# A change to a kernel

A Trainium2 kernel in Tile for eight cores. Each change is traced through the code before it is run; then its result is given, and at the end why.

## The inputs

From the reference program:

~~~python
D_MODEL = 2048
BATCH = 1
SEQ = 512
DEPTH = 1
CHUNK = 64
Q_BLOCK = 128
SSM_WIDTH = 1024
SSM_GROUP = 16
SSM_GROUPS = SSM_WIDTH // SSM_GROUP
SSM_STATE = 64
ATTN_WIDTH = 1024
N_HEADS = 8
HEAD_DIM = ATTN_WIDTH // N_HEADS // 2
V_DIM = 2 * HEAD_DIM
IN_WIDTH = SSM_WIDTH + 3 * ATTN_WIDTH + 2 * D_MODEL
_FF_RAW = -(-8 * D_MODEL // 3)
D_FF = -(-_FF_RAW // 256) * 256
N_BUCKETS = 32
MAX_DISTANCE = 128
RMS_EPS = 1e-6
SUBLN_EPS = 1e-5
kernel_name = "hybrid_s5_diffattn_gated_block"
~~~

The reference program's inputs, by name, type and shape, before any split over the cores:

~~~text
x: bfloat16 [1, 512, 2048]
norm1_w: bfloat16 [1, 2048]
w_in: bfloat16 [1, 2048, 8192]
lam_re: bfloat16 [1, 64, 64]
lam_im: bfloat16 [1, 64, 64]
log_step: bfloat16 [1, 64]
ssm_b_re: bfloat16 [1, 64, 64, 16]
ssm_b_im: bfloat16 [1, 64, 64, 16]
ssm_c_re: bfloat16 [1, 64, 16, 64]
ssm_c_im: bfloat16 [1, 64, 16, 64]
ssm_d: bfloat16 [1, 1024]
w_glu: bfloat16 [1, 1024, 1024]
b_glu: bfloat16 [1, 1024]
q_norm_w: bfloat16 [1, 64]
k_norm_w: bfloat16 [1, 64]
lambda_q1: bfloat16 [1, 64]
lambda_k1: bfloat16 [1, 64]
lambda_q2: bfloat16 [1, 64]
lambda_k2: bfloat16 [1, 64]
subln_w: bfloat16 [1, 128]
w_proj_ssm: bfloat16 [1, 1024, 2048]
w_proj_attn: bfloat16 [1, 1024, 2048]
w_out: bfloat16 [1, 2048, 2048]
rel_bias: bfloat16 [32, 8]
norm2_w: bfloat16 [1, 2048]
w_ffn_gate: bfloat16 [1, 2048, 5632]
w_ffn_up: bfloat16 [1, 2048, 5632]
w_ffn_down: bfloat16 [1, 5632, 2048]
~~~

## The kernel

This version passes the check below. Parts that the changes do not touch are left out, as marked.

~~~python
import math
import ml_dtypes
import numpy as np
import concourse.bass as bass
from concourse import mybir
AF = mybir.ActivationFunctionType
ALU = mybir.AluOpType
AX = mybir.AxisListType
BF = mybir.dt.bfloat16
F32 = mybir.dt.float32
FH = mybir.dt.float16
GROUPS = [list(range(8))]
ALL = ("core_a", "core_b", "hbm")
MAGIC = float(1.5 * 2**23)
TWO_PI = 6.2831845
LAMBDA_INIT = 0.2
def input_shard_spec():
    return {
# ... lines 19 to 31 left out
        "rel_bias": (None, ALL),
# ... lines 33 to 36 left out
def _bucket(rel):
# ... lines 38 to 42 left out
    return ret + min(15, 8 + int(math.floor(math.log(n / 8) / math.log(16) * 8 + 1e-9)))
def _consts():
# ... lines 45 to 50 left out
    oh = np.zeros((32, 640), np.float32)
    for r in range(639):
        oh[_bucket(r - 511), r] = 1.0
    return c.astype(ml_dtypes.bfloat16), oh.astype(ml_dtypes.bfloat16)
def kernel(tc, ins, outs):
    nc = tc.nc
    V, S, G, T, SP = nc.vector, nc.scalar, nc.gpsimd, nc.tensor, nc.sync
    cnp, ohnp = _consts()
    cst_d = nc.inline_tensor(cnp, name="cst_tab")
    oh_d = nc.inline_tensor(ohnp, name="oh_tab")
    bias_d = nc.dram_tensor("bias_row", [1, 640], BF)
    pid_sp = SP.partition_id()
    ET = mybir.EngineType
    with (
        tc.sbuf_pool(name="wts", bufs=1) as wp,
        tc.sbuf_pool(name="mid", bufs=1) as mp,
        tc.psum_pool(name="ps", bufs=1) as pp,
    ):
        def mm(name, shape=(128, 512), dt=F32):
            return pp.tile(list(shape), dt, name=name, tag="mm", bufs=3)
        def pair(name, shape=(128, 2, 512), dt=F32):
            return pp.tile(list(shape), dt, name=name, tag="pair", bufs=2)
        def tp(name, shape=(128, 1024), dt=BF):
            return pp.tile(list(shape), dt, name=name, tag="tp", bufs=1)
        def W(shape, name, dt=BF):
            return wp.tile(list(shape), dt, name=name)
        def M(shape, name, dt=BF):
# ... lines 78 to 80 left out
        Wf = [W([128, 4, 1408], f"Wf{q}") for q in range(4)]
        early_cm = tc.sbuf_pool(name="early", bufs=1)
        ep = early_cm.__enter__()
        def E(shape, name, dt=BF, **kw):
            return ep.tile(list(shape), dt, name=name, **kw)
        def E8(shape, name, dt=BF):
            return ep.tile(list(shape), dt, name=name, tag="b8k", bufs=3)
        def E4(shape, name, dt=BF):
            return ep.tile(list(shape), dt, name=name, tag="b4k", bufs=1)
        def E2(shape, name, dt=F32):
            return ep.tile(list(shape), dt, name=name, tag="b2k", bufs=10)
        def E1(shape, name, dt=F32):
            return ep.tile(list(shape), dt, name=name, tag="b1k", bufs=8)
        tgate = E([128, 4, 512], "tgate")
        start_cm = tc.manual_schedule(engines={ET.SP, ET.Pool, ET.DVE, ET.Activation, ET.PE})
        start_cm.__enter__()
        xs = [E8([128, 2, 2048], f"xs{n}") for n in range(2)]
        xs = [xs[n // 2][:, n % 2] for n in range(4)]
        xv = ins["x"][0].rearrange("(n p) d -> p n d", p=128)
# ... lines 100 to 110 stand in the diff
        jvec = cst[:, 384:389]
        flipb = cst[:, 392:520]
        lam2 = E([128, 2, 4], "lam2")
        lst = E([128, 4], "lst")
        bin_ = E([128, 2, 4, 16], "bin_")
# ... lines 116 to 131 stand in the diff
        qkw = E([128, 2], "qkw")
        sublw = E([128, 1], "sublw")
        w2 = W([128, 2], "w2")
        xo = E2([128, 4, 256], "xo", BF)
        win = ins["w_in"][0]
        Wu = E4([128, 16, 128], "Wu")
        Wqkv = E([128, 16, 384], "Wqkv")
        Wgt = [E([128, 16, 256], f"Wgt{g}") for g in range(2)]
        Wgl = W([128, 8, 128], "Wgl")
        Wpa = W([128, 8, 256], "Wpa")
        Wps = W([128, 8, 256], "Wps")
        Wo = W([128, 16, 256], "Wo")
        def wcols(c0, n):
            return win[:, bass.ds(pid_sp * n + c0, n)].rearrange("(k p) c -> p k c", p=128)
# ... lines 146 to 151 stand in the diff
            col(qkw[d * 64:d * 64 + 64, 0:1], "q_norm_w")
        SP.dma_start(out=Wqkv[:, :, 128:256], in_=wcols(2048, 128))
        for d in range(2):
            col(qkw[d * 64:d * 64 + 64, 1:2], "k_norm_w")
        SP.dma_start(out=Wqkv[:, :, 256:384], in_=wcols(3072, 128))
        SP.dma_start(out=Wgt[0][:], in_=wcols(4096, 256))
        for i, nm in enumerate(("lambda_q1", "lambda_k1", "lambda_q2", "lambda_k2")):
            SP.dma_start(out=lam4[:, i], in_=ins[nm][0].partition_broadcast(128))
        SP.dma_start(out=Wgt[1][:], in_=wcols(6144, 256))
        col(sublw[:], "subln_w")
        col(bglu[:], "b_glu")
        SP.dma_start(out=w2[:], in_=ins["norm2_w"][0][bass.ds(pid_sp * 256, 256)].rearrange("(m p) -> p m", p=128))
        SP.dma_start(out=xo[:], in_=ins["x"][0][:, bass.ds(pid_sp * 256, 256)].rearrange("(n p) c -> p n c", p=128))
        SP.dma_start(out=Wgl[:], in_=ins["w_glu"][0].rearrange("(k p) c -> p k c", p=128))
        SP.dma_start(out=Wpa[:], in_=ins["w_proj_attn"][0].rearrange("(k p) c -> p k c", p=128))
        SP.dma_start(out=Wps[:], in_=ins["w_proj_ssm"][0].rearrange("(k p) c -> p k c", p=128))
        SP.dma_start(out=Wo[:], in_=ins["w_out"][0].rearrange("(k p) c -> p k c", p=128))
        def after(d, mark):
            if mark is not None:
                tc.add_manual_dep(d.ins, mark.ins.name, mybir.DependencyInfo(mybir.DependencyClass.Sync, mybir.DependencyReason.DATA), reason="load behind the exchange")
        def wf_load(q, part, mark=None):
            src = [ins[nm][0].rearrange("(k p) c -> p k c", p=128)[:, q * 4:q * 4 + 4] for nm in ("w_ffn_gate", "w_ffn_up")]
            if part == 0:
                after(SP.dma_start(out=Wf[q][:, :, 0:704], in_=src[0]), mark)
            else:
                after(SP.dma_start(out=Wf[q][:, :, 704:768], in_=src[1][:, :, 640:704]), mark)
                after(SP.dma_start(out=Wf[q][:, :, 768:1408], in_=src[1][:, :, 0:640]), mark)
        for q in range(2):
            for part in range(2):
                wf_load(q, part)
        onesf = W([128, 128], "onesf", F32)
        nhalf = W([128, 20], "nhalf", F32)
        w1f = W([128, 16], "w1f", F32)
# ... lines 185 to 191 stand in the diff
            junk = E2([128, 1024], f"junk{n}", BF)
            junk2 = E2([128, 1024], f"junkv{n}", BF)
# ... lines 194 to 222 stand in the diff
        Bj = E2([128, 4, 2, 4, 2, 16], "Bj", BF)
        Cj = E2([128, 4, 2, 4, 2, 16], "Cj", BF)
        Ck = E([128, 2, 4, 2, 16], "Ck")
        rho = E2([128, 4, 128], "rho", F32)
# ... lines 227 to 261 stand in the diff
        G.tensor_tensor(xx, lr, dt_, ALU.mult)
        G.tensor_tensor(ph, li, dt_, ALU.mult)
# ... lines 264 to 270 stand in the diff
        G.tensor_tensor(jx[:], xx.unsqueeze(2).to_broadcast([128, 4, 5]), jv, ALU.mult)
        G.tensor_tensor(ang[:, 0], ph.unsqueeze(2).to_broadcast([128, 4, 5]), jv, ALU.mult)
        G.tensor_scalar(ang[:, 1], ang[:, 0], 0.25, None, ALU.add)
        angr = E([128, 2, 4, 5], "angr", F32)
        G.tensor_scalar(angr[:], ang[:], MAGIC, MAGIC, ALU.add, ALU.subtract)
        G.tensor_tensor(ang[:], ang[:], angr[:], ALU.subtract)
        nr, t0, t1, den, fr, fi = sm("nr"), sm("t0"), sm("t1"), sm("den"), sm("fr"), sm("fi")
        G.tensor_tensor(t0, lr, lr, ALU.mult)
# ... lines 279 to 287 stand in the diff
        sc = E([128, 2, 4, 5], "sc", F32)
        S.activation(sc[:], ang[:], AF.Sin, scale=TWO_PI)
# ... lines 290 to 313 stand in the diff
        G.tensor_tensor(ei[:], mag[:], sc[:, 0], ALU.mult)
        G.tensor_scalar(t0, mag[:, :, 1], 1.0, None, ALU.add)
        G.tensor_tensor(t0, t0, th, ALU.mult)
        G.tensor_tensor(t0, t0, sc[:, 1, :, 1], ALU.mult)
        G.tensor_tensor(t1, sh, sh, ALU.mult)
        G.tensor_scalar(t1, t1, -2.0, None, ALU.mult)
        G.tensor_tensor(nr, t1, t0, ALU.add)
# ... lines 321 to 323 left out
        G.tensor_tensor(t0, t0, t1, ALU.add)
        G.tensor_tensor(fr, t0, den, ALU.mult)
        t2, t3 = sm("t2"), sm("t3")
        G.tensor_tensor(t2, ni, lr, ALU.mult)
        G.tensor_tensor(t3, nr, li, ALU.mult)
        G.tensor_tensor(t2, t2, t3, ALU.subtract)
        G.tensor_tensor(fi, t2, den, ALU.mult)
        bbr = E([128, 4, 16], "bbr", F32)
        bbi = E([128, 4, 16], "bbi", F32)
        u0 = E([128, 4, 16], "u0", F32)
        u1 = E([128, 4, 16], "u1", F32)
        frb = fr.unsqueeze(2).to_broadcast([128, 4, 16])
        fib = fi.unsqueeze(2).to_broadcast([128, 4, 16])
        G.tensor_tensor(u0[:], bin_[:, 0], frb, ALU.mult)
        G.tensor_tensor(u1[:], bin_[:, 1], fib, ALU.mult)
        G.tensor_tensor(bbr[:], u0[:], u1[:], ALU.subtract)
        G.tensor_tensor(u0[:], bin_[:, 1], frb, ALU.mult)
        G.tensor_tensor(u1[:], bin_[:, 0], fib, ALU.mult)
        G.tensor_tensor(bbi[:], u0[:], u1[:], ALU.add)
        qq = {t: [E([128, 4, 4, 16], f"q{z}{t}", F32) for z in range(2)] for t in "bc"}
        def cmul(eng, dst, ar, ai, j0, neg, tag, ri):
            q0, q1 = qq[tag]
            def bc(e):
                return e[:, :, j0:j0 + 4].rearrange("p s j -> p j s").unsqueeze(3).to_broadcast([128, 4, 4, 16])
            def ab(a):
                return a.unsqueeze(1).to_broadcast([128, 4, 4, 16])
            if ri == 0:
                eng.tensor_tensor(q0[:], ab(ar), bc(er), ALU.mult)
                eng.tensor_tensor(q1[:], ab(ai), bc(ei), ALU.mult)
            else:
                eng.tensor_tensor(q0[:], ab(ar), bc(ei), ALU.mult)
                if neg:
                    eng.tensor_scalar(q0[:], q0[:], -1.0, None, ALU.mult)
                eng.tensor_tensor(q1[:], ab(ai), bc(er), ALU.mult)
            for gl in range(2):
                hp = slice(gl * 64, gl * 64 + 64)
                eng.tensor_tensor(dst[hp, :, ri, :, gl], q0[hp], q1[hp], ALU.subtract if (neg or ri == 0) else ALU.add)
        qT = E([128, 512], "qT", FH)
        kT = E([128, 512], "kT", FH)
        vt = E([128, 4, 128], "vt")
        oT = E([128, 512], "oT")
        pqs, rqs, qks = {}, {}, {}
        def qkv_mm(n, k0, k1, c0=0, c1=384):
# ... lines 367 to 382 stand in the diff
            qks[n] = qk
        def qkv_tr(n):
            pt = tp(f"pqk{n}", (128, 2, 128), FH)
            for i in range(2):
                T.transpose(pt[:, i], qks[n][:, 2 * i:2 * i + 2].rearrange("p g d -> p (g d)"), identh[:])
# ... lines 388 to 393 stand in the diff
            for m in range(2):
# ... lines 395 to 400 stand in the diff
            l2 = E([128, 2], f"l2{n}", F32)
            for m in range(2):
                S.activation(P[:, m, 0:N], ps[:, m, 0:N], AF.Exp, bias=mx[:, m:m + 1], accum_out=l2[:, m:m + 1])
            Ps[n], l2s[n] = P, l2
        def at_diff(n):
            N = 128 * (n + 1)
# ... lines 407 to 409 left out
            V.scalar_tensor_tensor(cc[:], l2s[n][:, 0:1], nlam, rl[:, 1:2], ALU.mult, ALU.mult)
            Pd = E1([128, 512], f"Pd{n}", BF)
            V.scalar_tensor_tensor(Pd[:, 0:N], Ps[n][:, 1, 0:N], cc[:], Ps[n][:, 0, 0:N], ALU.mult, ALU.add)
            rls[n], Pds[n] = rl, Pd
        PTs, pos = {}, {}
        def at_tr(n):
            pt = tp(f"ppt{n}", (128, 4, 128), BF)
            for b in range(n + 1):
                T.transpose(pt[:, b], Pds[n][:, b * 128:(b + 1) * 128], identb)
            PTs[n] = E1([128, 4, 128], f"PT{n}", BF)
            S.activation(PTs[n][:, 0:n + 1], pt[:, 0:n + 1], AF.Copy)
        def at_pv(n):
            po = mm(f"po{n}", (128, 128))
            for b in range(n + 1):
                T.matmul(po[:], PTs[n][:, b], vt[:, b], start=(b == 0), stop=(b == n))
            oj = E1([128, 128], f"oj{n}", F32)
            so = E([128, 1], f"so{n}", F32)
            S.activation(oj[:], po[:], AF.Square, scale=rls[n][:, 0:1], accum_out=so[:])
            G.tensor_scalar(so[:], so[:], 1.0 / 128, 1e-5, ALU.mult, ALU.add)
            G.tensor_tensor(so[:], so[:], nhalf[:, 0:1], ALU.pow)
            pos[n] = (po, so)
        def at_nrm(n):
            po, so = pos[n]
            on = E1([128, 128], f"on{n}", BF)
            V.tensor_scalar(on[:], po[:], rls[n][:, 0:1], so[:], ALU.mult, ALU.mult)
            ons[n] = on
        def at_out(n):
            pt2 = tp(f"pot{n}", (128, 128), BF)
            T.transpose(pt2[:], ons[n][:], identb)
            V.tensor_scalar(oT[:, n * 128:(n + 1) * 128], pt2[:], subw, None, ALU.mult)
            if n % 2 == 1:
                ah = slice(n * 128 - 128, n * 128 + 128)
                gather(c1, 1 + n // 2, attnG[:, :, ah], oT[:, ah])
        pgs = {}
        def gate(h, g, k0=0, k1=16):
            ts = slice(h * 256, h * 256 + 256)
            if k0 == 0:
# ... lines 447 to 455 stand in the diff
                wf_load(2 + z // 2, z % 2, t)
        def pxo(m):
            pt = mm(f"pxo{m}", (128, 4, 128), BF)
# ... lines 459 to 492 stand in the diff
        pb = tp("pb", (128, 4, 2, 128), BF)
        for j in range(4):
            for r in range(2):
                T.transpose(pb[:, j, r], Bj[:, j, r].rearrange("p s g c -> p (s g c)"), identb)
        S.activation(BT[:], pb[:], AF.Copy)
        Km = E([128, 4, 128], "Km")
        k0 = E2([128, 128], "k0")
        pk = mm("pk", (128, 4, 128), F32)
        for j in range(4):
            for st in range(4):
# ... lines 503 to 511 stand in the diff
        V.tensor_copy(dcf, dcol[:])
        V.scalar_tensor_tensor(Km[:, 0], identb, dcf, k0[:], ALU.mult, ALU.add)
        va = E8([128, 2, 2, 4, 128], "va", F32)
        vb = E8([128, 2, 4, 2, 128], "vb", F32)
        vv = va[:, 0]
        mts = (va[:, 1].rearrange("p a (b c) t -> p (a b) c t", b=2), vb[:, 0])
        pbus = [pair(f"pbu{pr}") for pr in range(2)]
        for pr in range(2):
            for s2 in range(2):
                st = pr * 2 + s2
                rows = slice(32 * st, 32 * st + 32)
# ... lines 523 to 530 stand in the diff
            m = [mts[pr][:, z] for z in range(4)]
            V.tensor_tensor(m[0], br, cs[:, ss], ALU.mult)
            V.tensor_tensor(m[1], bi, sn[:, ss], ALU.mult)
            V.tensor_tensor(m[2], bi, cs[:, ss], ALU.mult)
# ... lines 535 to 544 stand in the diff
        G.tensor_scalar(ident2[:], identb, 2.0, None, ALU.mult)
        lt = E([128, 64], "lt", F32)
        ld = sm("ld", 2)
# ... lines 548 to 566 stand in the diff
        py = mm("py", (128, 4, 128))
# ... lines 568 to 574 stand in the diff
        rr4 = E8([128, 4, 4, 128], "rr4")
        r0, r1, r2, r3 = (rr4[:, z] for z in range(4))
        V.tensor_tensor(r0, ww[:, 0], cs, ALU.mult)
        V.tensor_tensor(r1, ww[:, 1], sn, ALU.mult)
        V.tensor_tensor(SS[:, 0], r0, r1, ALU.subtract)
# ... lines 580 to 585 stand in the diff
            for i in range(4):
# ... lines 587 to 592 stand in the diff
        S.activation(g0[:], py[:], AF.Square)
# ... lines 594 to 600 stand in the diff
        ygG = E8([128, 8, 512], "ygG")
        coll1 = tc.collective(replica_groups=GROUPS, sems=7,
                              shared_outs=[yG[:], attnG[:], ygG[:], mG[0][:], mG[1][:]])
        c1 = coll1.__enter__()
# ... lines 605 to 619 stand in the diff
        at_pv(1)
        at_diff(2)
# ... lines 622 to 627 stand in the diff
        at_pv(2)
        at_diff(3)
        yg = E([128, 512], "yg")
        tg = E([128, 512], "tg")
        def glu(h):
            ts = slice(h * 256, h * 256 + 256)
            pgl = mm(f"pgl{h}", (128, 256))
            for k in range(8):
                T.matmul(pgl[:], Wgl[:, k], yG[:, k, ts], start=(k == 0), stop=(k == 7))
            S.activation(tg[:, ts], pgl[:], AF.Tanh, scale=0.25, bias=hb[:])
            V.scalar_tensor_tensor(yg[:, ts], tg[:, ts], 1.0, y2[:, ts], ALU.add, ALU.mult)
            gather(c1, 3 + h, ygG[:, :, ts], yg[:, ts])
        ams = {}
        def proj_attn(h):
            ts = slice(h * 256, h * 256 + 256)
            ams[h] = [E1([128, 256], f"am{h}{m}", BF) for m in range(2)]
            for m in range(2):
                pa = mm(f"pa{h}{m}", (128, 256))
                for k in range(8):
                    T.matmul(pa[:], Wpa[:, k, m * 128:(m + 1) * 128], attnG[:, k, ts], start=(k == 0), stop=(k == 7))
                V.scalar_tensor_tensor(ams[h][m][:], tgate[:, 2 + m, ts], 1.0, pa[:], ALU.add, ALU.mult)
        def proj_ssm(h):
            ts = slice(h * 256, h * 256 + 256)
            mo = E1([128, 2, 256], f"mo{h}", BF)
            for m in range(2):
                pz = mm(f"pz{h}{m}", (128, 256))
                for k in range(8):
                    T.matmul(pz[:], Wps[:, k, m * 128:(m + 1) * 128], ygG[:, k, ts], start=(k == 0), stop=(k == 7))
                bm = E1([128, 256], f"bm{h}{m}", F32)
                V.scalar_tensor_tensor(bm[:], tgate[:, m, ts], 1.0, pz[:], ALU.add, ALU.mult)
                V.scalar_tensor_tensor(mo[:, m], bm[:], 0.25, ams[h][m][:], ALU.mult, ALU.add)
            gather(c1, 5 + h, mG[h][:].rearrange("p r m f -> p r (m f)"), mo[:].rearrange("p m f -> p (m f)"))
        glu(0)
        at_nrm(2)
        at_tr(3)
        glu(1)
        at_out(2)
        at_pv(3)
# ... lines 666 to 681 left out
        def L(shape, name, dt=BF, **kw):
# ... lines 683 to 697 left out
        def wout(h, m):
            ts = slice(h * 256, h * 256 + 256)
            pw = mm(f"pw{h}{m}", (128, 256))
            for k in range(16):
                T.matmul(pw[:], Wo[:, k, m * 128:(m + 1) * 128], mG[h][:, k // 2, k % 2], start=(k == 0), stop=(k == 15))
            xf = L([128, 256], f"xf{m}", F32)
            V.scalar_tensor_tensor(xf[:], pw[:], 0.5, x_ownT[:, m, ts], ALU.mult, ALU.add)
            V.tensor_scalar(pays[h][:, m * 256:(m + 1) * 256], xf[:], w2f[:, m:m + 1], None, ALU.mult)
            sqx[h, m] = L([128, 256], f"sqx{h}{m}", F32)
# ... lines 707 to 713 stand in the diff
            st = L([128, 4], f"st{h}")
            V.tensor_copy(st[:, 0:2], pst[:])
            V.tensor_tensor(st[:, 2:4], pst[:], st[:, 0:2], ALU.subtract)
            gather(c2, 2 + h, stG[h][:], st[:])
        dgb = {}
        def stat_use(h):
            sr = L([128, 2], f"sr{h}", F32)
            V.tensor_reduce(sr[:], stG[h][:].rearrange("p r (z i) -> p i z r", z=2), AX.XY, ALU.add)
            V.tensor_scalar(sr[:], sr[:], 1.0 / 2048, 1e-6, ALU.mult, ALU.add)
            G.tensor_tensor(sr[:], sr[:], nhalf[:, 0:2], ALU.pow)
            for i in range(2):
# ... lines 725 to 731 stand in the diff
            S.activation(rb2[h][:], prr[:], AF.Copy)
        wout(0, 0)
        wout(0, 1)
        gather(c2, 0, x2G[0][:], pays[0][:])
        wout(1, 0)
        stat_send(0)
        wout(1, 1)
        gather(c2, 1, x2G[1][:], pays[1][:])
        dsrc = ins["w_ffn_down"][0].rearrange("(r f) c -> r f c", r=8)
        def wd_load(r, mark):
            after(SP.dma_start(out=Wd[:, r], in_=dsrc[r, 0:640].rearrange("(j p) c -> p j c", p=128)), mark)
            after(SP.dma_start(out=WdH[r * 16:(r + 1) * 16], in_=dsrc[r, 640:704].rearrange("(a b) c -> b a c", a=4)), mark)
        inc = [0, 0]
        for h in range(2):
            ts = slice(h * 256, h * 256 + 256)
            for j in range(6):
                pf = mm(f"pf{h}{j}", (128, 2, 256))
# ... lines 749 to 751 left out
                us = L([128, 256], f"us{j % 2}", BF)
                tt = L([128, 256], f"tt{j % 2}", BF)
                hh = L([128, 256], f"hh{j % 2}", BF)
                if j < 5:
                    for z in range(2):
                        for k in range(16):
                            T.matmul(pf[:, z], Wf[k // 4][:, k % 4, z * 768 + j * 128:z * 768 + (j + 1) * 128],
# ... lines 759 to 761 left out
                else:
                    for k in range(16):
                        T.matmul(pf[:, 0], Wf[k // 4][:, k % 4, 640:768],
# ... lines 765 to 778 left out
                S.activation(tt[pz], gs[pz], AF.Tanh, scale=0.5)
                V.tensor_tensor(us[pz], up, ru, ALU.mult)
                V.scalar_tensor_tensor(hh[pz], tt[pz], 1.0, gs[pz], ALU.add, ALU.mult)
                V.tensor_tensor(hid[pz], hh[pz], us[pz], ALU.mult)
                if j < 5:
                    inc[h] += c2.remote_dma_broadcast_einops(hG[:, :, j, ts], hid[:], remote_sem=c2.sems[4 + h], repeat="R p f -> S p R f")
                else:
                    inc[h] += c2.remote_dma_broadcast_einops(hH[:, :, ts], hid[0:64], remote_sem=c2.sems[4 + h],
                                                             repeat="R (a b) f -> S (R b) a f", sizes={"a": 4, "b": 16})
            c2.wait_inc(c2.sems[4 + h], inc[h], acquire=[hG[:, :, :, ts], hH[:, :, ts]])
        si = 6
        for n in range(4):
            tn = slice(n * 128, n * 128 + 128)
            ob = L([128, 256], f"ob{n}")
            for c0, c1_ in ((0, 256),) if n < 3 else ((0, 128), (128, 256)):
                pd = mm(f"pd{n}{c0}", (128, 256))
                po = pd[:, 0:c1_ - c0]
                if c1_ - c0 == 256:
                    for m in range(2):
                        T.matmul(pd[:, m * 128:(m + 1) * 128], x2T[:, m, tn], ident2[:], start=(m == 0), stop=False, skip_group_check=True)
                else:
                    T.matmul(po, x2T[:, c0 // 128, tn], ident2[:], start=True, stop=False, skip_group_check=True)
                for j in range(5):
                    for r in range(8):
                        T.matmul(po, hG[:, r, j, tn], Wd[:, r, j, c0:c1_], start=False, stop=False, skip_group_check=True)
# ... lines 804 to 812 left out
~~~

## The check

Each version is built for the chip and then run in the instruction-level simulator with its race detector on. The run must end, and the outputs must be finite and agree with the reference within bounds. A version can fail by a data race, a semaphore race, a deadlock, NaN or inf, wrong values, a read of memory that it has not written, or a refusal by the build. The simulator fills memory that was never written with NaN and refuses most reads of bytes that still belong to an earlier tile. Tile gives a tile its slot at its first write; tiles of one tag take their slots in the order in which the code first writes them, while other ready work may be reordered; a deadlock over slots is found when the kernel is built.

## Change 1, to the kernel above

~~~diff
--- before.py
+++ after.py
@@ -100,11 +100,9 @@
         cst = W([128, 520], "cst")
         w1r = E([16, 128], "w1r")
         SP.dma_start(out=xs[0], in_=xv[:, 0])
+        S.dma_start(out=cst[:], in_=cst_d[:, :])
+        S.dma_start(out=w1r[:], in_=ins["norm1_w"][0].rearrange("(k p) -> k p", p=128))
         SP.dma_start(out=xs[1], in_=xv[:, 1])
-        SP.dma_start(out=cst[:], in_=cst_d[:, :])
-        SP.dma_start(out=w1r[:], in_=ins["norm1_w"][0].rearrange("(k p) -> k p", p=128))
-        SP.dma_start(out=xs[2], in_=xv[:, 2])
-        SP.dma_start(out=xs[3], in_=xv[:, 3])
         identb = cst[:, 0:128]
         kvec = cst[:, 128:256]
         mask32 = cst[:, 256:384]
@@ -116,16 +114,17 @@
         cin = E([128, 2, 2, 64], "cin")
         oh = E2([32, 640], "oh", BF)
         relb = E([32, 1], "relb")
+        for gl in range(2):
+            S.dma_start(out=lst[gl * 64:gl * 64 + 64], in_=ins["log_step"][0].rearrange("(st gl) -> gl st", gl=2)[gl].partition_broadcast(64))
         for i, nm in enumerate(("lam_re", "lam_im")):
             G.dma_start(out=lam2[:, i], in_=ins[nm][0].rearrange("(st gl) s -> (gl s) st", gl=2))
-        for gl in range(2):
-            G.dma_start(out=lst[gl * 64:gl * 64 + 64], in_=ins["log_step"][0].rearrange("(st gl) -> gl st", gl=2)[gl].partition_broadcast(64))
-        G.dma_start(out=relb[:], in_=ins["rel_bias"][:, :])
-        G.dma_start(out=oh[:], in_=oh_d[:, :])
         def bc_load(i):
             G.dma_start(out=bin_[:, i], in_=ins[("ssm_b_re", "ssm_b_im")[i]][0].rearrange("(st gl) s c -> (gl s) st c", gl=2))
             G.dma_start(out=cin[:, i, 0], in_=ins[("ssm_c_re", "ssm_c_im")[i]][0].rearrange("g c s -> (g c) s"))
         bc_load(0)
+        bc_load(1)
+        G.dma_start(out=relb[:], in_=ins["rel_bias"][:, :])
+        G.dma_start(out=oh[:], in_=oh_d[:, :])
         dcol = E([128, 1], "dcol")
         bglu = W([128, 1], "bglu")
         lam4 = E([128, 4, 64], "lam4")
@@ -146,6 +145,8 @@
         def col(t, nm):
             SP.dma_start(out=t, in_=ins[nm][0].rearrange("(p o) -> p o", o=1))
         SP.dma_start(out=Wu[:], in_=wcols(0, 128))
+        SP.dma_start(out=xs[2], in_=xv[:, 2])
+        SP.dma_start(out=xs[3], in_=xv[:, 3])
         col(dcol[:], "ssm_d")
         SP.dma_start(out=Wqkv[:, :, 0:128], in_=wcols(1024, 128))
         for d in range(2):
@@ -185,7 +186,8 @@
         V.memset(onesf[:], 1.0)
         V.memset(nhalf[:, 0:16], -0.5)
         V.memset(nhalf[:, 16:20], -1.0)
-        xT = E([128, 16, 512], "xT", FH)
+        xTh = [E([128, 16, 256], f"xT{h}", (BF, FH)[h]) for h in range(2)]
+        rb0 = E([128, 256], "rb0", F32)
         rstd1 = E([128, 4], "rstd1", F32)
         ss1 = E([128, 8], "ss1", F32)
         def squares(n):
@@ -194,29 +196,52 @@
             S.activation(junk[:], xs[n][:, 0:1024], AF.Square, accum_out=ss1[:, n:n + 1])
             V.tensor_tensor_reduce(junk2[:], xs[n][:, 1024:2048], xs[n][:, 1024:2048], 1.0, 0.0, ALU.mult, ALU.add,
                                    accum_out=ss1[:, 4 + n:5 + n])
+        mss = {}
         def stat(n):
-            ms = E([128, 1], f"ms{n}", F32)
-            V.tensor_tensor(ms[:], ss1[:, n:n + 1], ss1[:, 4 + n:5 + n], ALU.add)
-            V.tensor_scalar(ms[:], ms[:], 1.0 / 2048, 1e-6, ALU.mult, ALU.add)
-            G.tensor_tensor(rstd1[:, n:n + 1], ms[:], nhalf[:, 0:1], ALU.pow)
+            mss[n] = E([128, 1], f"ms{n}", F32)
+            V.tensor_scalar(mss[n][:], ss1[:, n:n + 1], ss1[:, 4 + n:5 + n], 2048.0 * 1e-6, ALU.add, ALU.add)
+            G.tensor_tensor(rstd1[:, n:n + 1], mss[n][:], nhalf[:, 0:1], ALU.pow)
         dgs = {}
         def diag(n):
-            dgs[n] = E([128, 128], f"dgx{n}")
+            dgs[n] = E1([128, 128], f"dgx{n}", BF if n >= 2 else F32)
             V.tensor_scalar(dgs[n][:], identb, rstd1[:, n:n + 1], None, ALU.mult)
-        def xpose(h, kgs):
-            for kg in kgs:
-                pt = (pair if kg in (2, 4, 7) else mm)(f"xt{h}{kg}", (128, 2, 256))[:]
-                for kk in range(2):
-                    k = kg * 2 + kk
-                    for i in range(2):
-                        T.matmul(pt[:, kk, i * 128:(i + 1) * 128], xs[2 * h + i][:, k * 128:(k + 1) * 128], dgs[2 * h + i][:], start=True, stop=True)
-                if kg % 2 == 0:
-                    for kk in range(2):
-                        k = kg * 2 + kk
-                        S.activation(xT[:, k, h * 256:(h + 1) * 256], pt[:, kk], AF.Copy, scale=w1f[:, k:k + 1])
-                else:
-                    V.tensor_tensor(xT[:, kg * 2:kg * 2 + 2, h * 256:(h + 1) * 256], pt,
-                                    w1f[:, kg * 2:kg * 2 + 2].unsqueeze(2).to_broadcast([128, 2, 256]), ALU.mult)
+        def evac(eng, h, k, n, src):
+            if eng is S:
+                for z in range(n):
+                    S.activation(xTh[h][:, k + z], src[:, z], AF.Copy, scale=w1f[:, k + z:k + z + 1])
+            else:
+                V.tensor_tensor(xTh[h][:, k:k + n], src, w1f[:, k:k + n].unsqueeze(2).to_broadcast([128, n, 256]), ALU.mult)
+        def xpose_raw():
+            pts = [(mm if kg < 3 else pair)(f"xr{kg}", (128, 4, 256), BF) for kg in range(4)]
+            for i in range(2):
+                for k in range(16):
+                    T.transpose(pts[k // 4][:, k % 4, i * 128:(i + 1) * 128], xs[i][:, k * 128:(k + 1) * 128], identb)
+            for kg in range(4):
+                evac(S, 0, kg * 4, 2, pts[kg][:, 0:2])
+                evac(V, 0, kg * 4 + 2, 2, pts[kg][:, 2:4])
+        def xpose_norm():
+            spans = {"A": (0, 4), "B": (4, 4), "C": (8, 2), "D": (10, 2), "E": (12, 2), "F": (14, 2)}
+            pts = {}
+            def mms(g, i):
+                k0, n = spans[g]
+                if g not in pts:
+                    pts[g] = (pair if n == 4 else mm)(f"xt{g}", (128, n, 256))
+                for z in range(n):
+                    T.matmul(pts[g][:, z, i * 128:(i + 1) * 128], xs[2 + i][:, (k0 + z) * 128:(k0 + z + 1) * 128], dgs[2 + i][:], start=True, stop=True)
+            def out(g, eng):
+                evac(eng, 1, spans[g][0], spans[g][1], pts[g][:])
+            for g in "CDEAB":
+                mms(g, 0)
+            for g in "CDEAB":
+                mms(g, 1)
+            out("C", V)
+            out("D", S)
+            mms("F", 0)
+            mms("F", 1)
+            out("E", V)
+            out("A", S)
+            out("B", V)
+            out("F", S)
         identh = W([128, 128], "identh", FH)
         ident2 = W([128, 128], "ident2")
         Hb = E([128, 512], "Hb")
@@ -227,35 +252,22 @@
         pu = tp("pu", (128, 512), F32)
         def u_half(h):
             for k in range(16):
-                T.matmul(pu[:, h * 256:(h + 1) * 256], Wu[:, k], xT[:, k, h * 256:(h + 1) * 256], start=(k == 0), stop=(k == 15))
+                T.matmul(pu[:, h * 256:(h + 1) * 256], Wu[:, k], xTh[h][:, k], start=(k == 0), stop=(k == 15))
         f = {}
         def sm(name, cols=4):
             f[name] = E([128, cols], "s_" + name, F32)
             return f[name][:]
+        dt_ = sm("dt")
+        pw1 = pair("pw1", (128, 16), BF)
+        T.transpose(pw1[:], w1r[:], identb[0:16, 0:16])
         squares(0)
-        stat(0)
-        squares(1)
-        prb = pair("prb")
-        T.matmul(prb[0:1, 0, :], relb[:], oh[:, 0:512], start=True, stop=True)
-        T.matmul(prb[0:1, 1, 0:128], relb[:], oh[:, 512:640], start=True, stop=True)
-        brow = E2([1, 640], "brow", BF)
-        S.activation(brow[:], prb[0:1].rearrange("p a b -> p (a b)")[:, 0:640], AF.Copy)
-        pw1 = mm("pw1", (128, 16), BF)
-        T.transpose(pw1[:], w1r[:], identb[0:16, 0:16])
-        diag(0)
-        stat(1)
-        V.tensor_copy(w1f[:], pw1[:])
-        G.dma_start(out=bias_d[:, :], in_=brow[:])
-        bc_load(1)
-        diag(1)
-        squares(2)
-        stat(2)
+        V.tensor_scalar(w1f[:], pw1[:], math.sqrt(2048.0), None, ALU.mult)
+        S.activation(dt_, lst[:], AF.Exp)
         G.memset(Hb[64:128, 448:512], -1e30)
-        dt_ = sm("dt")
-        S.activation(dt_, lst[:], AF.Exp)
-        xpose(0, range(0, 4))
-        squares(3)
-        diag(2)
+        G.tensor_copy(identh[:], identb)
+        G.memset(Bj[:], 0.0)
+        G.memset(Ck[:], 0.0)
+        G.memset(Cj[:], 0.0)
         lr, li, xx, ph, rr = sm("lr"), sm("li"), sm("xx"), sm("ph"), sm("rr")
         G.tensor_scalar(lr, lam2[:, 0], -1e-4, None, ALU.min)
         G.tensor_copy(li, lam2[:, 1])
@@ -264,7 +276,6 @@
         G.tensor_scalar(ph, ph, 1.0 / (2 * math.pi), None, ALU.mult)
         G.tensor_scalar(rr, ph, MAGIC, MAGIC, ALU.add, ALU.subtract)
         G.tensor_tensor(ph, ph, rr, ALU.subtract)
-        stat(3)
         jx = E([128, 4, 5], "jx", F32)
         ang = E([128, 2, 4, 5], "ang", F32)
         jv = jvec.unsqueeze(1).to_broadcast([128, 4, 5])
@@ -279,9 +290,13 @@
         G.tensor_tensor(t1, li, li, ALU.mult)
         G.tensor_tensor(den, t0, t1, ALU.add)
         G.tensor_tensor(den, den, nhalf[:, 16:20], ALU.pow)
-        diag(3)
         mag = E([128, 4, 5], "mag", F32)
-        xpose(0, range(4, 8))
+        xpose_raw()
+        squares(1)
+        stat(0)
+        stat(1)
+        diag(0)
+        diag(1)
         S.activation(mag[:], jx[:], AF.Exp)
         th = sm("th")
         S.activation(th, xx, AF.Tanh, scale=0.5)
@@ -290,24 +305,31 @@
         sh = sm("sh")
         S.activation(sh, ph, AF.Sin, scale=TWO_PI / 2)
         u_half(0)
-        xpose(1, range(0, 8))
-        u_half(1)
+        prb = pair("prb")
+        T.matmul(prb[0:1, 0, :], relb[:], oh[:, 0:512], start=True, stop=True)
+        T.matmul(prb[0:1, 1, 0:128], relb[:], oh[:, 512:640], start=True, stop=True)
+        brow = E2([1, 640], "brow", BF)
+        S.activation(brow[:], prb[0:1].rearrange("p a b -> p (a b)")[:, 0:640], AF.Copy)
+        prx = mm("prx", (128, 256))
+        for i in range(2):
+            T.matmul(prx[:, i * 128:(i + 1) * 128], onesf[:], dgs[i][:], start=True, stop=True)
+        S.activation(rb0[:], prx[:], AF.Copy)
+        V.tensor_copy(cin[:, :, 1], cin[:, :, 0])
+        pc = mm("pc", (128, 2, 128), BF)
+        for i in range(2):
+            T.transpose(pc[:, i], cin[:, i].rearrange("p d s -> p (d s)"), identb)
+        squares(2)
+        stat(2)
+        squares(3)
+        stat(3)
+        G.dma_start(out=bias_d[:, :], in_=brow[:])
+        diag(2)
+        ctf = E([128, 2, 4, 16], "ctf", F32)
+        diag(3)
+        xpose_norm()
         uT = E([128, 4, 128], "uT")
-        G.tensor_copy(identh[:], identb)
-        G.memset(Bj[:], 0.0)
-        G.memset(Ck[:], 0.0)
-        V.tensor_copy(cin[:, :, 1], cin[:, :, 0])
-        tang2 = E8([128, 2, 2, 4, 128], "tang2", F32)
-        tang, tangr = tang2[:, 0], tang2[:, 1]
-        for st in range(4):
-            V.tensor_scalar(tang[:, 0, st], kvec, ph[:, st:st + 1], None, ALU.mult)
-            V.tensor_scalar(tang[:, 1, st], kvec, ph[:, st:st + 1], 0.25, ALU.mult, ALU.add)
-        V.tensor_scalar(tangr, tang, MAGIC, MAGIC, ALU.add, ALU.subtract)
-        V.tensor_tensor(tang, tang, tangr, ALU.subtract)
-        S.activation(uT[:], pu[:].rearrange("p (k i) -> p i k", i=4), AF.Copy)
-        rot = E2([128, 2, 4, 128], "rot", BF)
-        S.activation(rot[:], tang, AF.Sin, scale=TWO_PI)
-        sn, cs = rot[:, 0], rot[:, 1]
+        def uview(ap):
+            return ap.rearrange("p (k i) -> p i k", i=4)
         er = E([128, 4, 5], "er", F32)
         ei = E([128, 4, 5], "ei", F32)
         G.tensor_tensor(er[:], mag[:], sc[:, 1], ALU.mult)
@@ -367,16 +389,19 @@
             if n not in pqs:
                 pqs[n] = mm(f"pq{n}", (128, 384))
             for k in range(k0, k1):
-                T.matmul(pqs[n][:, c0:c1], xT[:, k, n * 128:(n + 1) * 128], Wqkv[:, k, c0:c1], start=(k == 0), stop=(k == 15))
+                T.matmul(pqs[n][:, c0:c1], xTh[n // 2][:, k, (n % 2) * 128:(n % 2) * 128 + 128], Wqkv[:, k, c0:c1], start=(k == 0), stop=(k == 15))
         def qkv_stat(n):
             sq = E1([128, 4, 64], f"sq{n}", F32)
             S.activation(sq[:].rearrange("p g d -> p (g d)"), pqs[n][:, 0:256], AF.Square)
-            S.activation(vt[:, n], pqs[n][:, 256:384], AF.Copy)
             s4 = E([128, 4], f"s4{n}", F32)
             V.tensor_reduce(s4[:], sq[:], AX.X, ALU.add)
-            V.tensor_scalar(s4[:], s4[:], 1.0 / 64, 1e-6, ALU.mult, ALU.add)
+            eps = 1e-6 if n >= 2 else mse[:, n:n + 1]
+            V.tensor_scalar(s4[:], s4[:], 1.0 / 64, eps, ALU.mult, ALU.add)
             rqs[n] = E([128, 4], f"rq{n}", F32)
             G.tensor_tensor(rqs[n][:], s4[:], nhalf[:, 0:4], ALU.pow)
+        mse = E([128, 2], "mse", F32)
+        def v_out(n):
+            S.activation(vt[:, n], pqs[n][:, 256:384], AF.Copy, scale=rstd1[:, n:n + 1] if n < 2 else 1.0)
         def qkv_norm(n):
             qk = E1([128, 4, 64], f"qk{n}", FH)
             V.tensor_tensor(qk[:], pqs[n][:, 0:256].rearrange("p (g d) -> p g d", g=4), rqs[n][:].unsqueeze(2).to_broadcast([128, 4, 64]), ALU.mult)
@@ -388,6 +413,7 @@
             S.activation(qT[:, n * 128:(n + 1) * 128], pt[:, 0], AF.Copy)
             S.activation(kT[:, n * 128:(n + 1) * 128], pt[:, 1], AF.Copy, scale=kscale)
         Ps, l2s, rls, Pds, ons = {}, {}, {}, {}, {}
+        scs = {}
         def at_scores(n):
             N = 128 * (n + 1)
             ps = pair(f"ps{n}")
@@ -395,6 +421,10 @@
                 hp = slice(64 * m, 64 * m + 64)
                 T.matmul(ps[:, m, 0:N], flipb, Hb[:, 512 - N:512], start=True, stop=False)
                 T.matmul(ps[:, m, 0:N], qT[hp, n * 128:(n + 1) * 128], kT[hp, 0:N], start=False, stop=True)
+            scs[n] = ps
+        def at_max(n):
+            N = 128 * (n + 1)
+            ps = scs[n]
             mx = E([128, 2], f"mx{n}", F32)
             V.tensor_reduce(mx[:], ps[:, :, 0:N], AX.X, ALU.max, negate=True)
             P = E2([128, 2, 512], f"P{n}", BF)
@@ -447,9 +477,11 @@
                 pgs[h, g] = mm(f"pg{h}{g}", (128, 256))
             pg = pgs[h, g]
             for k in range(k0, k1):
-                T.matmul(pg[:], Wgt[g // 2][:, k, (g % 2) * 128:(g % 2) * 128 + 128], xT[:, k, ts], start=(k == 0), stop=(k == 15))
+                T.matmul(pg[:], Wgt[g // 2][:, k, (g % 2) * 128:(g % 2) * 128 + 128], xTh[h][:, k], start=(k == 0), stop=(k == 15))
             if k1 < 16:
                 return
+            if h == 0:
+                V.tensor_tensor(pg[:], pg[:], rb0[:], ALU.mult)
             t = S.activation(tgate[:, g, ts], pg[:], AF.Tanh, scale=0.5)
             if 3 <= h * 4 + g <= 6:
                 z = h * 4 + g - 3
@@ -459,34 +491,58 @@
             for n in range(4):
                 T.transpose(pt[:, n], xo[:, n, m * 128:(m + 1) * 128], identb)
             S.activation(x_ownT[:, m], pt[:].rearrange("p n t -> p (n t)"), AF.Copy)
+        for n in range(2):
+            V.tensor_scalar(mse[:, n:n + 1], mss[n][:], 1e-6, None, ALU.mult)
+        qkv_mm(0, 0, 16, 0, 128)
+        qkv_mm(1, 0, 16, 0, 128)
+        u_half(1)
+        V.tensor_tensor(uT[:, :, 0:64], uview(pu[:, 0:256]), uview(rb0[:]), ALU.mult)
+        S.activation(uT[:, :, 64:128], uview(pu[:, 256:512]), AF.Copy)
+        tang2 = E8([128, 2, 2, 4, 128], "tang2", F32)
+        tang, tangr = tang2[:, 0], tang2[:, 1]
+        for st in range(4):
+            V.tensor_scalar(tang[:, 0, st], kvec, ph[:, st:st + 1], None, ALU.mult)
+            V.tensor_scalar(tang[:, 1, st], kvec, ph[:, st:st + 1], 0.25, ALU.mult, ALU.add)
+        V.tensor_scalar(tangr, tang, MAGIC, MAGIC, ALU.add, ALU.subtract)
+        V.tensor_tensor(tang, tang, tangr, ALU.subtract)
+        rot = E2([128, 2, 4, 128], "rot", BF)
+        S.activation(rot[:], tang, AF.Sin, scale=TWO_PI)
+        sn, cs = rot[:, 0], rot[:, 1]
         kscale = sm("kscale", 1)
         V.tensor_tensor(kscale, qkw[:, 0:1], qkw[:, 1:2], ALU.mult)
         V.tensor_scalar(kscale, kscale, 0.125, None, ALU.mult)
-        V.memset(Cj[:], 0.0)
-        pc = mm("pc", (128, 2, 128), BF)
-        for i in range(2):
-            T.transpose(pc[:, i], cin[:, i].rearrange("p d s -> p (d s)"), identb)
-        ctf = E([128, 2, 4, 16], "ctf", F32)
         for gl in range(2):
             hp = slice(gl * 64, gl * 64 + 64)
             pcv = pc[hp].rearrange("p i (st gl c) -> p i st gl c", gl=2, c=16)
             V.tensor_copy(ctf[hp], pcv[:, :, :, gl])
             V.tensor_copy(Ck[hp, 0, :, gl], ctf[hp, 0])
             V.tensor_scalar(Ck[hp, 1, :, gl], ctf[hp, 1], -1.0, None, ALU.mult)
-        qkv_mm(0, 0, 16, 0, 256)
-        qkv_mm(0, 0, 16, 256, 384)
+        cmul(G, Bj, bbr[:], bbi[:], 0, False, "b", 0)
+        G.dma_start(out=Hb[0:64], in_=bass.AP(bias_d, 0, [[1, 64], [1, 512]]))
+        G.dma_start(out=Hb[64:128, 0:448], in_=bass.AP(bias_d, 64, [[1, 64], [1, 448]]))
+        cmul(V, Bj, bbr[:], bbi[:], 0, False, "c", 1)
+        qkv_mm(2, 0, 16, 0, 128)
+        qkv_mm(0, 0, 16, 128, 256)
         qkv_stat(0)
-        cmul(G, Bj, bbr[:], bbi[:], 0, False, "b", 0)
-        cmul(V, Bj, bbr[:], bbi[:], 0, False, "c", 1)
-        qkv_mm(1, 0, 16)
+        qkv_mm(1, 0, 16, 128, 256)
         qkv_norm(0)
-        qkv_mm(2, 0, 8)
-        qkv_tr(0)
-        qkv_mm(2, 8, 16)
         qkv_stat(1)
         cmul(V, Cj, ctf[:, 0], ctf[:, 1], 1, True, "c", 0)
-        G.dma_start(out=Hb[0:64], in_=bass.AP(bias_d, 0, [[1, 64], [1, 512]]))
-        G.dma_start(out=Hb[64:128, 0:448], in_=bass.AP(bias_d, 64, [[1, 64], [1, 448]]))
+        qkv_mm(2, 0, 16, 128, 256)
+        qkv_norm(1)
+        qkv_stat(2)
+        cmul(G, Cj, ctf[:, 0], ctf[:, 1], 1, True, "b", 1)
+        qkv_mm(0, 0, 16, 256, 384)
+        qkv_tr(0)
+        v_out(0)
+        qkv_mm(1, 0, 16, 256, 384)
+        qkv_tr(1)
+        v_out(1)
+        qkv_mm(2, 0, 16, 256, 384)
+        qkv_norm(2)
+        v_out(2)
+        qkv_mm(3, 0, 16, 0, 256)
+        qkv_stat(3)
         G.tensor_copy(rho[:], mag[:, :, 4:5].to_broadcast([128, 4, 128]))
         G.memset(rho[:, :, 0:1], 0.0)
         BT = E2([128, 4, 2, 128], "BT", BF)
@@ -503,9 +559,8 @@
                 for r in range(2):
                     T.matmul(pk[:, j, st * 32:(st + 1) * 32], Bj[:, j, r].rearrange("p s g c -> p (s g c)"),
                              Ck[:, r, st].rearrange("p g c -> p (g c)"), start=(r == 0), stop=(r == 1))
-        qkv_norm(1)
-        qkv_mm(3, 0, 8)
-        qkv_tr(1)
+        qkv_mm(3, 0, 16, 256, 384)
+        v_out(3)
         V.tensor_tensor(k0[:], pk[:, 0], mask32, ALU.mult)
         V.tensor_tensor(Km[:, 1:4], pk[:, 1:4], mask32.unsqueeze(1).to_broadcast([128, 3, 128]), ALU.mult)
         dcf = sm("dcf", 1)
@@ -523,8 +578,6 @@
                 for r in range(2):
                     for i in range(4):
                         T.matmul(pbus[pr][:, s2, r * 128:(r + 1) * 128], BT[rows, 3 - i, r], uT[rows, i], start=(i == 0), stop=(i == 3))
-        qkv_stat(2)
-        cmul(V, Cj, ctf[:, 0], ctf[:, 1], 1, True, "c", 1)
         def mults(pr):
             ss = slice(pr * 2, pr * 2 + 2)
             br, bi = pbus[pr][:, :, 0:128], pbus[pr][:, :, 128:256]
@@ -535,10 +588,8 @@
             V.tensor_tensor(m[3], br, sn[:, ss], ALU.mult)
             V.tensor_tensor(vv[:, 0, ss], m[0], m[1], ALU.add)
             G.tensor_tensor(vv[:, 1, ss], m[2], m[3], ALU.subtract)
+        qkv_norm(3)
         mults(0)
-        qkv_norm(2)
-        qkv_mm(3, 8, 16)
-        qkv_stat(3)
         mults(1)
         gate(0, 0)
         qkv_tr(2)
@@ -548,19 +599,11 @@
         V.tensor_tensor_reduce(lt[:], lam4[:, 0], lam4[:, 1], 1.0, 0.0, ALU.mult, ALU.add, accum_out=ld[:, 0:1])
         V.tensor_tensor_reduce(lt[:], lam4[:, 2], lam4[:, 3], 1.0, 0.0, ALU.mult, ALU.add, accum_out=ld[:, 1:2])
         S.activation(ld, ld, AF.Exp)
-        nlam = sm("nlam", 1)
-        V.tensor_tensor(nlam, ld[:, 1:2], ld[:, 0:1], ALU.subtract)
-        V.tensor_scalar(nlam, nlam, LAMBDA_INIT, None, ALU.subtract)
-        subw = sm("subw", 1)
-        V.tensor_scalar(subw, sublw[:], 1.0 - LAMBDA_INIT, None, ALU.mult)
-        w2f = W([128, 2], "w2f", F32)
-        V.tensor_copy(w2f[:], w2[:])
-        hb = E([128, 1], "hb", F32)
-        V.tensor_scalar(hb[:], bglu[:], 0.5, None, ALU.mult)
         ww = E2([128, 2, 4, 128], "ww", BF)
         V.tensor_tensor_scan(ww[:, 0].rearrange("p s k -> p (s k)"), rho[:].rearrange("p s k -> p (s k)"),
                              vv[:, 0].rearrange("p s k -> p (s k)"), 0.0, ALU.mult, ALU.add)
         at_scores(0)
+        at_max(0)
         V.tensor_tensor_scan(ww[:, 1].rearrange("p s k -> p (s k)"), rho[:].rearrange("p s k -> p (s k)"),
                              vv[:, 1].rearrange("p s k -> p (s k)"), 0.0, ALU.mult, ALU.add)
         gate(0, 1, 0, 8)
@@ -568,7 +611,6 @@
         for j in range(4):
             T.matmul(py[:, j:4].rearrange("p i k -> p (i k)"), Km[:, j], uT[:, 0:4 - j].rearrange("p i k -> p (i k)"),
                      start=(j == 0), stop=False, skip_group_check=True)
-        qkv_norm(3)
         gate(0, 1, 8, 16)
         qkv_tr(3)
         SS = E2([128, 2, 4, 128], "SS", BF)
@@ -580,6 +622,15 @@
         V.tensor_tensor(r2, ww[:, 0], sn, ALU.mult)
         V.tensor_tensor(r3, ww[:, 1], cs, ALU.mult)
         V.tensor_tensor(SS[:, 1], r2, r3, ALU.add)
+        nlam = sm("nlam", 1)
+        V.tensor_tensor(nlam, ld[:, 1:2], ld[:, 0:1], ALU.subtract)
+        V.tensor_scalar(nlam, nlam, LAMBDA_INIT, None, ALU.subtract)
+        subw = sm("subw", 1)
+        V.tensor_scalar(subw, sublw[:], 1.0 - LAMBDA_INIT, None, ALU.mult)
+        w2f = W([128, 2], "w2f", F32)
+        V.tensor_copy(w2f[:], w2[:])
+        hb = E([128, 1], "hb", F32)
+        V.tensor_scalar(hb[:], bglu[:], 0.5, None, ALU.mult)
         at_diff(0)
         gate(0, 2)
         for st in range(4):
@@ -587,6 +638,7 @@
                 for r in range(2):
                     T.matmul(py[st * 32:(st + 1) * 32, i, 1:128], Cj[:, i, r, st].rearrange("p g c -> p (g c)"),
                              SS[:, r, st, 0:127], start=False, stop=(r == 1 and i == 3), skip_group_check=True)
+        at_tr(0)
         y2 = E([128, 512], "y2")
         g0 = E2([128, 4, 128], "g0", F32)
         g1 = E2([128, 4, 128], "g1", F32)
@@ -594,7 +646,6 @@
         V.tensor_scalar(g0[:], g0[:], 0.044715, 1.0, ALU.mult, ALU.add)
         V.tensor_tensor(g1[:], g0[:], py[:], ALU.mult)
         S.activation(g1[:], g1[:], AF.Tanh, scale=math.sqrt(2.0 / math.pi))
-        at_scores(1)
         gate(0, 3, 0, 8)
         yG = E8([128, 8, 512], "yG")
         attnG = E8([128, 8, 512], "attnG")
@@ -605,15 +656,17 @@
         def gather(c, i, dst, src, pat="R p f -> S p R f", acq=None, sizes=None):
             inc = c.remote_dma_broadcast_einops(dst, src, remote_sem=c.sems[i], repeat=pat, sizes=sizes)
             c.wait_inc(c.sems[i], inc, acquire=[acq if acq is not None else dst])
-        at_tr(0)
+        at_scores(1)
+        at_max(1)
+        at_pv(0)
         gate(0, 3, 8, 16)
         V.scalar_tensor_tensor(y2[:].rearrange("p (k i) -> p i k", i=4), g1[:], 1.0, py[:], ALU.add, ALU.mult)
         gather(c1, 0, yG[:], y2[:])
-        at_pv(0)
         at_diff(1)
         at_scores(2)
         gate(1, 0, 0, 8)
         at_nrm(0)
+        at_max(2)
         at_tr(1)
         gate(1, 0, 8, 16)
         at_out(0)
@@ -622,6 +675,7 @@
         at_scores(3)
         gate(1, 1, 0, 8)
         at_nrm(1)
+        at_max(3)
         at_tr(2)
         gate(1, 1, 8, 16)
         at_out(1)
@@ -707,7 +761,7 @@
             S.activation(sqx[h, m][:], xf[:], AF.Square)
             V.tensor_copy(x2T[:, m, ts], xf[:])
         def stat_send(h):
-            pst = tp(f"pst{h}", (128, 2), F32)
+            pst = pair(f"pst{h}", (128, 2), F32)
             for i in range(2):
                 for m in range(2):
                     T.matmul(pst[:, i:i + 1], sqx[h, m][:, i * 128:(i + 1) * 128], onesf[:, 0:1], start=(m == 0), stop=(m == 1))
@@ -725,7 +779,7 @@
                 dgb[h, i] = L([128, 128], f"dgb{i}", F32)
                 V.tensor_scalar(dgb[h, i][:], identb, sr[:, i:i + 1], None, ALU.mult)
         def stat_row(h):
-            prr = tp(f"prr{h}", (128, 256), F32)
+            prr = pair(f"prr{h}", (128, 256), F32)
             for i in range(2):
                 dg = dgb[h, i]
                 T.matmul(prr[:, i * 128:(i + 1) * 128], onesf[:], dg[:], start=True, stop=True)
~~~

### Trace

**Step 1, the diff in order.**
- Start loads: `cst`, `w1r` and `lst` move to the ACT queue; `xs[2]`, `xs[3]` follow `Wu` on SP; `bc_load(1)` moves ahead of `relb` and `oh`.
- `xT` splits into `xTh[0]` (BF) and `xTh[1]` (FH); `rb0` is added.
- `stat` yields a scaled `mss`; `diag` moves to tag `b1k`, with F32 for n below 2.
- `xpose` becomes `xpose_raw` (mm x3, pair x1) and `xpose_norm` (mm for C, D, E, F; pair for A, B).
- `pw1` moves to tag pair; `w1f` is multiplied by sqrt(2048).
- `prb`, `prx` and the transposes into `pc` (tag mm) come before `xpose_norm`; the readers of `pc` come after it.
- `qkv_stat`, `v_out` and `gate` undo the missing normalisation of half 0.
- `uT`, `tang2`, the q, k and v products, and the cmul calls are re-ordered.
- `at_scores` is split into scores and `at_max`; the `nlam` group and `at_tr(0)` move.
- `pst` and `prr` go from tp to pair.

**Step 2, the scaling.** `stat` computes `ss1[n] + ss1[4+n] + 2048e-6`, which is 2048·(mean square + eps). Its power -0.5 is rstd/sqrt(2048), and `w1f` carries the missing sqrt(2048). For half 0 the products are unnormalised by 1/rstd1, so the mean square of q is larger by `mss`. The epsilon must then be 1e-6·`mss`, which is `mse[:, n:n + 1]`, written by the loop before `qkv_mm(0, 0, 16, 0, 128)`. `v_out` multiplies by `rstd1`. The values agree.

**Step 3, `rb0`.** `T.matmul(prx[...], onesf[:], dgs[i][:])` sums each column of a diagonal, so every partition holds rstd1 of token i·128+column. Both operands are F32. `rb0` is [128, 256], copied by S. `gate(0, g)` does `V.tensor_tensor(pg[:], pg[:], rb0[:], ALU.mult)`: one PSUM input, one SBUF input, an F32 PSUM output. The Trainium skill's PSUM page allows VectorE one PSUM tensor input and 4-byte writes, so the operands are legal. `uT` uses `uview` on both inputs, each [128, 4, 64]; the shapes match.

**Step 4, bank sizes.** mm has 3 slots of 2 KiB (128x512 F32), pair 2 slots of 4 KiB, tp one of 2 KiB: 3 + 4 + 1 = 8 banks, all of PSUM. `xr{kg}` is 4·256·2 = 2048 bytes. `xtC` is 2·256·4 = 2048 bytes. `xtA` is 4·256·4 = 4096 bytes in pair. All fit their slots, and no matmul output crosses a bank. There is no spare bank, so slot lifetimes decide whether PE moves.

**Step 5, mm slots through `xpose_raw`.** The first mm tiles are xr0, xr1 and xr2, in slots 0, 1 and 2; xr3 takes a pair slot beside `pw1`. All transposes for i = 0 and 1 come first, then `evac(S, ...)` and `evac(V, ...)` read all four. No fourth mm tile is requested in between, so nothing blocks here. The three slots come free after the eight evacuations.

**Step 6, mm slots from `prx` to `xpose_norm`.** Question: how many mm tiles are live when `mms("E", 0)` wants its slot?
- `prx`: first mm tile after the raw set. Its only reader is `S.activation(rb0[:], prx[:], AF.Copy)`, before `xpose_norm`. It is released without any later PE work.
- `pc = mm("pc", (128, 2, 128), BF)`: written by two `T.transpose` calls. Its readers come through `pcv = pc[hp].rearrange(...)`: `V.tensor_copy(ctf[hp], pcv[:, :, :, gl])`, once per gl. The printed text has those after `xpose_norm()`, after `u_half(1)`, after the `tang2` work and after `kscale`. Only `ctf = E(...)` stands before `xpose_norm`, and that line reads nothing.
- C takes the third slot. D takes the slot that `prx` gave back. Now pc, C and D occupy all three.
- E is the next mm tile, first written by `mms("E", 0)`. It needs one of pc, C or D to be released.

**Step 7, who can release one.** The loops are `for g in "CDEAB": mms(g, 0)` and then `for g in "CDEAB": mms(g, 1)`. On PE the written order is C0, D0, E0, A0, B0, C1, D1, E1, and so on, each with 2 or 4 matmuls.
- C is released after `out("C", V)`, which reads `pts["C"][:]` whole and so depends on C1. C1 is behind E0 on PE.
- D is released after `out("D", S)`, which depends on D1, also behind E0.
- pc is released after the `ctf` copies on V. V has `out("C", V)` ahead of those copies, and that waits for C1.

So E0 waits for pc, C or D, and each of those waits for PE work behind E0. The cycle is PE: E0 → C1; V: `out("C")` → `ctf` copies; slot: `ctf` copies → E0. It does not depend on which free slot an allocation takes: four tiles are wanted in three slots.

**Step 8, can reordering break the cycle?** Moving C1 ahead of E0 would let C be evacuated, and E would follow. But the whole section runs inside `tc.manual_schedule(engines={ET.SP, ET.Pool, ET.DVE, ET.Activation, ET.PE})`, entered before `xs` and not left in any printed line before `xpose_norm`. It names PE and DVE, so both appear to keep the written order. Moving the V copies ahead of `out("C", V)` would also help, and the same list forbids that. The exact rule of that context is not printed, which is the one doubt.

**Step 9, does an earlier version of this pattern exist?** Before the change `pc` was made after the three `xpose` calls and was read soon after, followed by `qkv_mm(0, ...)`, so at most three mm tiles were live. The new placement lets pc span the one place that holds three accumulators at once. The later places are satisfied: pq0 and pq1 with pc make three, and the copies precede `qkv_mm(2, ...)`.

**Step 10, remaining places, briefly.** Pair: `prb` is read by S before A and B ask, xr3 is evacuated earlier, so A and B get both slots. `pu` in tp holds two groups; half 0 finished before half 1 begins, so clearing its written bits does no harm. tp is next taken by `pqk0` or `pb`, after the `uT` reads. Tag `b1k` takes four 256 or 512 byte tiles into 8 slots of 1 KiB. `Cj` and `Bj` are cleared by G before the cmul writes. `at_max(n)` reads `scs[n]`; ps3 asks for a pair slot after `at_max(1)` and `at_max(2)` stand in order, so two suffice. `xTh[0]` and `Wu` are both BF. No NaN or unwritten read was found.

**Step 11, weighing.** The slot cycle of steps 6 and 7 holds on every schedule that keeps PE in written order, and the check finds such a cycle when the kernel is built, before any value is computed. The numeric changes close. The forecast is a build-time deadlock: `xtE` waits for a mm slot while `pc`, `xtC` and `xtD` hold all three. The doubt left is whether the manual schedule could let C1 pass E0.

Verdict before the run: it deadlocks (chance of passing: 8 in 100).

### Result

The version deadlocked.

~~~text
concourse.bass_interp.DeadlockException: Deadlock detected!
Tile xtE_376 (needed by I-377, InstMatmult from kernel.py::230) is waiting for a slot of tag 'mm' of pool 'ps' (bufs=3); all of that tag's slots are held by pc_347, xtC_370, xtD_373.
If the tiles on a line above must be live at the same time, raise bufs= for their tag or give some of them another tag.
Core 0, ins I-378, InstMatmult from kernel.py::230 deadlocked waiting for instruction I-377, InstMatmult from kernel.py::230 to start in instruction I-378
Core 0, ins I-380, InstMatmult from kernel.py::230 deadlocked waiting for instruction I-378, InstMatmult from kernel.py::230 to start in instruction I-380
Core 0, ins I-385, InstMatmult from kernel.py::230 deadlocked waiting for instruction I-383, InstMatmult from kernels/tile_own_b
~~~

## Trying a fix

Steps 6 and 7 found it: `xtE_376` (I-377) waits for one of the three `mm` slots, held by `pc_347`, `xtC_370` and `xtD_373`. The last printed line is cut. The repair must read `pc` before `xpose_norm()`; moving only the `ctf` copies keeps its early transposes.

~~~diff
--- before.py
+++ after.py
@@ -326,4 +326,8 @@
         diag(2)
         ctf = E([128, 2, 4, 16], "ctf", F32)
+        for gl in range(2):
+            hp = slice(gl * 64, gl * 64 + 64)
+            pcv = pc[hp].rearrange("p i (st gl c) -> p i st gl c", gl=2, c=16)
+            V.tensor_copy(ctf[hp], pcv[:, :, :, gl])
         diag(3)
         xpose_norm()
@@ -514,6 +518,4 @@
         for gl in range(2):
             hp = slice(gl * 64, gl * 64 + 64)
-            pcv = pc[hp].rearrange("p i (st gl c) -> p i st gl c", gl=2, c=16)
-            V.tensor_copy(ctf[hp], pcv[:, :, :, gl])
             V.tensor_copy(Ck[hp, 0, :, gl], ctf[hp, 0])
             V.tensor_scalar(Ck[hp, 1, :, gl], ctf[hp, 1], -1.0, None, ALU.mult)
~~~

The copies now wait only for `pc` transposes that precede them, so `prx` and `pc` give back two slots and C, D and E fit. F is written after `out("C", V)` and `out("D", S)`. `ctf` has its own buffer, so no space is added, and the `Ck` copies keep their place. The remaining risk is a fault hidden behind this one: a later slot cycle in the re-ordered q, k and v section, or values of the unnormalised half out of bounds. Chance of passing: 82 in 100.

The patched version passed the check.

The run confirms that the slot cycle is gone and that no later fault stops the check; the patched version was not run on a chip. The patch cures the fault and keeps the early `pc` transposes. It gives up a little freedom on V: `diag(3)` now stands behind the `ctf` copies. "wait only for `pc` transposes" is false: in V's written order the copies also stand behind `diag(2)`. "The repair must read `pc` before `xpose_norm()`" is too strict: writing the `pc` transposes after `xpose_norm()`, as before the change, would also take `pc` out of the count there, but it would give up their early place. No other printed place needs mending.

## Why change 1 failed

The rule that decides: when all slots of a tag are held, a new tile waits until one of the holders is released, and where the release of every holder lies behind the waiting instruction on engines that keep their written order, none ever comes. The code and the message show it. Before the change each group of `xpose` was evacuated before a later one needed its slot, and `pc` was not yet written there. The build stops while the instructions are being ordered, so no program exists and nothing reaches a chip.

The trace in hindsight. The forecast of the deadlock was right, and steps 6 and 7 decided it. Step 9 is false in "the one place that holds three accumulators at once": `pq0`, `pq1` and `pq2` are also live together. The span that matters is the loop where `pc` makes a fourth. The doubt in step 8, whether C's second half could pass E's first, is answered by the outcome: E's later matmul I-378 waits for I-377 to start, and C's second half did not go ahead to free a slot. The rule of `tc.manual_schedule` was a guess there, resting on its engine list. Step 11 is false in "holds on every schedule that keeps PE in written order": V must keep its order too, since `ctf` copies run ahead of `out("C", V)` would release `pc` and give E its slot, as step 8 itself says. The patched version writes those copies ahead of `xpose_norm()` and passed. No second fault was named, and none showed.

To carry over. When a change lengthens the life of a tile across the first writes of other tiles of its tag, count the live tiles at each first write up to that tile's last reader. Where the count passes the tag's `bufs`, check that the release of at least one holder does not depend on work behind the waiting instruction on engines that keep their written order.
